# A change to a kernel

A Trainium2 kernel in Tile. Each change is traced through the code before it is run; then its result is given, and at the end why.

## The inputs

From the reference program:

~~~python
D_MODEL = 1024
BATCH = 1
SEQ = 2048
DEPTH = 1
DEC_BATCH = 1
DEC_SEQ = 32
PAST_LEN = 1024
CHUNK = 64
N_HEADS = 8
N_KV = 2
HEAD_DIM = 128
ATT_W = N_HEADS * HEAD_DIM
KV_W = N_KV * HEAD_DIM
ROT_FRAC = 4
ROPE_THETA = 500000.0
IDX_HEADS = 8
IDX_DIM = 64
TOPK_MAX = 256
CONV_W = 3
CONV_DIM = D_MODEL
Q_BLOCK = 128
EPS = 1e-6
SPLIT_SIZES = (ATT_W, KV_W, KV_W, ATT_W, IDX_HEADS * IDX_DIM, IDX_DIM, IDX_HEADS,
               CONV_DIM, CONV_DIM, CONV_DIM, CONV_DIM, D_MODEL, D_MODEL)
PROJ_W = 4 * ATT_W // 2 + 2 * KV_W + IDX_HEADS * IDX_DIM + IDX_DIM + IDX_HEADS + 4 * CONV_DIM + 2 * D_MODEL
kernel_name = "hybrid_streaming_dsa_shortconv_step"
_drawn_inputs = setup_inputs
def setup_inputs(seed: int = 0) -> dict:
    key = jax.random.key(seed)
    ks = jax.random.split(key, 20)
    f = jnp.float32
    nrm = lambda k, shape, s: jax.random.normal(k, shape, f) * s
    return {
        "x_prompt": nrm(ks[0], (BATCH, SEQ, D_MODEL), 1.0),
        "x_sample": nrm(ks[1], (DEC_BATCH, DEC_SEQ, D_MODEL), 1.0),
        "cache_k": nrm(ks[2], (DEC_BATCH, PAST_LEN, N_KV, HEAD_DIM), 1.0),
        "cache_v": nrm(ks[3], (DEC_BATCH, PAST_LEN, N_KV, HEAD_DIM), 1.0),
        "cache_idx_k": nrm(ks[4], (DEC_BATCH, PAST_LEN, IDX_DIM), 1.0),
        "state_conv": nrm(ks[5], (DEC_BATCH, CONV_W - 1, CONV_DIM), 1.0),
        "c_prompt": nrm(ks[6], (BATCH, D_MODEL), 1.0),
        "c_sample": nrm(ks[7], (DEC_BATCH, D_MODEL), 1.0),
        "w_ada": nrm(ks[8], (D_MODEL, 3 * D_MODEL), 0.5 * D_MODEL ** -0.5),
        "b_ada": nrm(ks[9], (3 * D_MODEL,), 0.01),
        "norm_g": 1.0 + nrm(ks[10], (D_MODEL,), 0.02),
        "w_in": nrm(ks[11], (D_MODEL, PROJ_W), D_MODEL ** -0.5),
        "q_norm_g": 1.0 + nrm(ks[12], (HEAD_DIM,), 0.02),
        "k_norm_g": 1.0 + nrm(ks[13], (HEAD_DIM,), 0.02),
        "conv_w": nrm(ks[14], (CONV_W, CONV_DIM), CONV_W ** -0.5),
        "w_pa": nrm(ks[15], (ATT_W, D_MODEL), ATT_W ** -0.5),
        "w_pb": nrm(ks[16], (CONV_DIM, D_MODEL), CONV_DIM ** -0.5),
        "w_out": nrm(ks[17], (D_MODEL, D_MODEL), D_MODEL ** -0.5),
    }
def setup_inputs(seed=0):
    import zlib
    import numpy as np
    out = dict(_drawn_inputs(seed))
    spreads = {}
    factors = {'cache_k': 7.457,
     'cache_v': 5.783,
     'cache_idx_k': 6.604,
     'state_conv': 2.8,
     'b_ada': 2.865,
     'q_norm_g': 8.0,
     'k_norm_g': 2.766}
    for name, (base, spread) in spreads.items():
        noise = np.random.default_rng([zlib.crc32(name.encode()), seed]).standard_normal(out[name].shape)
        drawn = base * np.exp(spread * noise) if base else spread * noise
        out[name] = __import__('jax').numpy.asarray(drawn.astype(out[name].dtype))
    for name, factor in factors.items():
        out[name] = (out[name] * factor).astype(out[name].dtype)
    return out
~~~

## The kernel

This version passes the check below. Parts that the changes do not touch are left out, as marked.

~~~python
import math
from contextlib import ExitStack
import numpy as np
import concourse.bass as bass
import concourse.tile as tile
from concourse import mybir
from concourse._compat import with_exitstack
F32 = mybir.dt.float32
F32R = mybir.dt.float32r
BF16 = mybir.dt.bfloat16
I32 = mybir.dt.int32
AF = mybir.ActivationFunctionType
# ... lines 13 to 16 left out
P = 128
D = 1024
KT = 8
# ... lines 20 to 27 left out
TB = 352
# ... lines 29 to 32 left out
TAKEN = -3.3e38
HUGE = 3.0e38
ROUNDS = 11
LATE = 4000
DVE_EVERY = 3
AHEAD = 3
EARLY = 300
FAST = 1.06
WAIT = 6.0
CQ, CK, CV, CZA, CQI, CKI, CWI = 0, 1024, 1280, 1536, 2560, 3072, 3136
CU, CBG, CCG, CZB, CGA, CGB = 3144, 4168, 5192, 6216, 7240, 8264
FCOL = (CCG, CU, CGA, CGB, CZB, CBG, CZA)
PAIRS = []
for _u in range(KT // 2):
    PAIRS += [("gg", _u, 2 * KT + _u), ("q", 2 * _u, 7 * KT + 2 * _u)]
for _ct in range(KT):
    _z = _ct // 2 % 2 + 4 * (_ct // 4)
    _mid = ("za", _z, 6 * KT + _z) if _ct % 2 else ("gg", KT // 2 + _ct // 2, 2 * KT + KT // 2 + _ct // 2)
# ... lines 51 to 58 stand in the diff
    for _c, _w in _cols:
        for _a in range(0, _w, P):
            TOFF[_c + _a] = _o
            _o += KT * min(P, _w - _a)
TCOLS = _o
SUMS_AT = (1, 4, 7, 10, 12, 15, 18, 20, 23, 26, 29, 32, 35)
class Env:
    def __init__(self, **kw):
        self.__dict__.update(kw)
def cuts(n, unit=P, most=4):
    k = n // unit
    parts = []
    m = -(-k // most)
    for i in range(m):
        parts.append((k // m + (1 if i < k % m else 0)) * unit)
    out, o = [], 0
    for w in parts:
        out.append((o, w))
        o += w
    return out
def weave(main, side, fast):
    tm = float(sum(c for c, _ in main)) or 1.0
    ts_ = float(sum(c for c, _ in side)) or 1.0
    done, j, acc = 0.0, 0, 0.0
    for c, f in main:
        f()
        done += c / tm
        while j < len(side) and (acc + 0.5 * side[j][0]) / ts_ <= done * fast:
            acc += side[j][0]
            side[j][1]()
            j += 1
    while j < len(side):
        side[j][1]()
        j += 1
@with_exitstack
def body(ctx, tc, x_prompt, x_sample, cache_k, cache_v, cache_idx_k, state_conv, c_prompt, c_sample,
# ... lines 95 to 97 left out
    V, S, G, T = nc.vector, nc.scalar, nc.gpsimd, nc.tensor
# ... lines 99 to 101 left out
    def nm(s):
        uid[0] += 1
        return f"{s}_{uid[0]}"
# ... lines 105 to 109 left out
    cp = ctx.enter_context(tc.tile_pool(name="cp", bufs=1))
# ... lines 111 to 146 left out
    wi = cp.tile([P, 17, 8], F32, name="wi")
# ... lines 148 to 162 left out
    def rsqrt_mean(dst, ss, n, width, tmp):
        V.tensor_scalar(tmp, ss, 1.0 / n, EPS, ALU.mult, ALU.add)
        G.tensor_tensor(dst, tmp, half[:tmp.shape[0], :width], ALU.pow)
    def split(hi, lo, src, eng=None):
        S.copy(hi, src)
        (eng or V).tensor_tensor(lo, src, hi.bitcast(F32), ALU.subtract)
    convw = vecs[:, 32:56].rearrange("p (j k) -> p j k", j=3)
    def idx_key(env, dst, off, src, n):
        d2 = env.small()
        G.tensor_copy(d2[:n, 0:64], src)
        G.tensor_copy(d2[:n, 64:128], src)
        def rest():
            pt = env.pst.tile([P, 512], F32, name=nm("pt"), tag="pt")
            T.transpose(pt[:, :n], d2[:n, :128], ident[:n, :n])
            hi = env.fp.tile([P, P], F32R, name=nm("kh"), tag="kh", bufs=1)
            S.copy(hi[:, :n], pt[:, :n])
            S.copy(dst[0:64, off:off + n], pt[0:64, :n])
            V.tensor_tensor(dst[64:128, off:off + n], pt[64:128, :n], hi[64:128, :n].bitcast(F32), ALU.subtract)
        return rest
    def index_steps(env, b, full):
# ... lines 183 to 189 left out
        steps = []
        def prep(g):
# ... lines 192 to 203 left out
            split(qh[:, :, :n], ql[:, :, :n], pt[:, :, :n])
            st["q", g] = qh, ql
        def head_weights():
# ... lines 207 to 209 left out
            for g in range(2):
                V.tensor_tensor(dw[:NS, P * g:P * g + P].rearrange("p (h q) -> p h q", h=4), ident[:NS, :NS].unsqueeze(1).to_broadcast([NS, 4, NS]),
                                wi[:NS, b, 4 * g:4 * g + 4].unsqueeze(2).to_broadcast([NS, 4, NS]), ALU.mult)
                T.transpose(pt[:, NS * g:NS * g + NS], dw[:NS, P * g:P * g + P], ident[:NS, :NS])
            V.tensor_copy(wt, pt[:, :2 * NS])
        def four(o, w):
# ... lines 216 to 218 left out
            for g in range(2):
                qh, ql = [x.rearrange("p h q -> p (h q)") for x in st["q", g]]
                pi = pst.tile([P, 512], F32, name=nm("pi"), tag="pt")
                T.matmul(pi[:, :w], qh, keys[:, o:o + w], start=True, stop=False)
                T.matmul(pi[:, :w], ql, keys[:, o:o + w], start=False, stop=True)
                r = small()
                S.activation(r[:, :w], pi[:, :w], AF.Relu)
                rs.append(r)
            st["r", o] = rs
        def summed(o, w):
            pi = psi.tile([P, 512], F32, name=nm("pi"), tag="pi")
            for g, r in enumerate(st.pop(("r", o))):
                T.matmul(pi[:NS, :w], st["w16"][:, NS * g:NS * g + NS], r[:, :w], start=(g == 0), stop=(g == 1))
            V.tensor_copy(st["sc"][:NS, o:o + w], pi[:NS, :w])
        def score(h, o, w):
# ... lines 234 to 238 left out
            pi = psi.tile([P, 512], F32, name=nm("pi"), tag="pi") if st["n"] % 3 == 0 else pst.tile([P, 512], F32, name=nm("pi"), tag="pt")
            T.matmul(pi[:n, :w], qh[:, h % 4, :n], keys[:, o:o + w], start=True, stop=False)
            T.matmul(pi[:n, :w], ql[:, h % 4, :n], keys[:, o:o + w], start=False, stop=True)
            S.activation(pi[:n, :w], pi[:n, :w], AF.Relu)
            if h == 0:
                V.tensor_scalar(sc[:n, o:o + w], pi[:n, :w], wi[:n, b, h:h + 1], None, ALU.mult)
            else:
                V.scalar_tensor_tensor(sc[:n, o:o + w], pi[:n, :w], wi[:n, b, h:h + 1], sc[:n, o:o + w], ALU.mult, ALU.add)
# ... lines 247 to 260 left out
        first = (0.7, lambda: prep(0))
# ... lines 262 to 273 left out
        if full:
            steps.insert(0, first)
# ... lines 276 to 285 left out
        def bracket():
# ... lines 287 to 290 left out
            S.activation(ga[:n, :l0], sc[:n, :l0], AF.Copy, accum_out=w[:n, 0:1])
            S.activation(ga[:n, :l0], sc[:n, :l0], AF.Square, accum_out=w[:n, 1:2])
            close()
            S.activation(ga[:n, :L], sc[:n, :L], AF.Sign, accum_out=w[:n, 56:57])
            S.activation(ga[:n, :L], ga[:n, :L], AF.Square, accum_out=w[:n, 57:58])
            G.tensor_scalar(w[:n, 2:4], w[:n, 0:2], 1.0 / l0, None, ALU.mult)
            G.tensor_tensor(w[:n, 4:5], w[:n, 2:3], w[:n, 2:3], ALU.mult)
            G.tensor_tensor(w[:n, 4:5], w[:n, 3:4], w[:n, 4:5], ALU.subtract)
            G.tensor_scalar(w[:n, 4:5], w[:n, 4:5], 0.0, None, ALU.max)
            G.tensor_tensor(w[:n, 5:6], w[:n, 4:5], rowc[:n, 1:2], ALU.pow)
# ... lines 301 to 304 left out
        def bisect(i):
            w = st["w"]
            t = w[:n, 6:7]
            if i % DVE_EVERY:
                S.activation(st["low"][:n, :L], st["sc"][:n, :L], AF.Sign, bias=t, scale=-1.0, accum_out=w[:n, 7:8])
# ... lines 310 to 314 left out
        def pick():
            w, sc, low = st["w"], st["sc"], st["low"]
            hi = w[:n, 9:10]
            V.tensor_tensor(hi, w[:n, 6:7], w[:n, 16 + ROUNDS:17 + ROUNDS], ALU.add)
            count(w[:n, 10:11], hi)
# ... lines 320 to 342 left out
            G.tensor_scalar(w[:n, 15:16], r, -4.0, None, ALU.add)
            G.tensor_tensor(w[:n, 15:16], w[:n, 15:16], w[:n, 15:16], ALU.mult)
            G.tensor_scalar(w[:n, 15:16], w[:n, 15:16], 16.5, None, ALU.is_gt)
            G.tensor_tensor(w[:n, 15:16], w[:n, 15:16], nz, ALU.mult)
            G.tensor_tensor(flag[:n], flag[:n], w[:n, 15:16], ALU.add)
# ... lines 348 to 353 left out
            S.activation(mb[:n, :L], low[:n, :L], AF.Copy, bias=NEG, scale=-NEG)
# ... lines 355 to 362 left out
        return first, steps, rest
    def differences(x, o, keep=lambda i: i):
        for d, p, q in ((o[0], x[0][1], x[0][0]), (o[1], x[1][1], x[0][1]), (o[2], x[1][1], o[0]), (o[3], x[1][0], o[2])):
            keep(G.tensor_tensor(d, p, q, ALU.subtract))
    def sample_pieces(src, dst, to, r0):
# ... lines 368 to 370 left out
        for k in range(2):
            G.tensor_copy(o[:, :, 2 * k:2 * k + 2, :], x[:, :, k, :, :])
# ... lines 373 to 375 left out
    def sample_steps(env):
        steps = []
        def group(g):
# ... lines 379 to 397 left out
            def logits(c):
# ... lines 399 to 405 left out
                S.copy(kt_[:, :n], pt[:, :n])
# ... lines 407 to 410 left out
            def softmax():
                w = st["w"]
                V.tensor_scalar(w[:, 3:4], w[:, 2:3], w[:, 6:7], -1.0, ALU.mult, ALU.mult)
                S.activation(st["s"], st["s"], AF.Exp, bias=w[:, 3:4], scale=w[:, 6:7], accum_out=w[:, 4:5])
                V.reciprocal(w[:, 5:6], w[:, 4:5])
                st["po"] = env.psi.tile([P, 512], F32, name=nm("po"), tag="pi")
            def weigh(c):
# ... lines 418 to 426 left out
                S.copy(p_[:m, :nj * P], pt[:m, :nj * P])
# ... lines 428 to 430 left out
            def close():
# ... lines 432 to 436 left out
                S.copy(a[:, 0:P], po[:, 0:P])
                V.tensor_tensor(a[:, 0:P], a[:, 0:P], po[:, P:2 * P], ALU.mult)
                store(a_s, a[:, 0:P].rearrange("p (h q) -> p h q", h=4))
            def gate():
# ... lines 441 to 443 left out
                G.tensor_tensor(z[:, 0:P], z[:, 0:P], z[:, P:2 * P], ALU.mult)
# ... lines 445 to 459 left out
    pst = pix.enter_context(tc.tile_pool(name="pst", bufs=2, space=PSUM))
    psi = pix.enter_context(tc.tile_pool(name="psi", bufs=1, space=PSUM))
# ... lines 462 to 470 left out
    def acc():
        return psm.tile([P, 512], F32, name=nm("pm"), tag="pm")
    with ExitStack() as p1:
        xp = p1.enter_context(tc.tile_pool(name="xp", bufs=1))
        wp = p1.enter_context(tc.tile_pool(name="wp", bufs=1))
# ... lines 476 to 482 left out
        def ada_load(i):
            src = w_ada[i].rearrange("p (k c) -> p k c", k=KT)
            k = ADA.index(i)
            if k == 7:
                ws = [xtile().rearrange("p (k c) -> p k c", k=4) for _ in range(2)]
# ... lines 488 to 507 left out
        def ada(i, pm, ws, hi, lo, pa):
            if hi is None:
                for kt in range(KT):
                    w = ws[0][:, kt, :] if len(ws) == 1 else ws[kt // 4][:, kt % 4, :]
                    T.matmul(pa[:4, :256], cs[:, kt, :].bitcast(F32), w, start=(kt == 0), stop=(kt == KT - 1))
            else:
                split(hi, lo, ws[0])
                for kt in range(KT):
                    T.matmul(pa[:4, :256], cs[:, kt, :], hi[:, kt, :], start=(kt == 0), stop=False)
                    T.matmul(pa[:4, :256], cs[:, kt, :], lo[:, kt, :], start=False, stop=(kt == KT - 1))
            row = ip.tile([P, 4, 2, 64], F32, name=nm("row"), tag="qd", bufs=2).rearrange("p a b c -> p (a b c)")
            V.tensor_copy(row[:4, :256], pa[:4, :256])
            for f in range(2):
                o = (i * 2 + f) * 4
                T.transpose(pm[:, o:o + 4], row[:4, f * P:(f + 1) * P], ident[:4, :4])
        def ada_bias(pm, f0, f1):
            pv_ = pm[:, 4 * f0:4 * f1].rearrange("p (f v) -> p f v", v=4)
            V.tensor_tensor(mod[:, f0:f1, :], pv_[:, :, 0:2], vecs[:, f0:f1].unsqueeze(2).to_broadcast([P, f1 - f0, 2]), ALU.add)
            V.tensor_tensor(mod[:, f0:f1, :], pv_[:, :, 2:4], mod[:, f0:f1, :], ALU.add)
# ... lines 527 to 533 stand in the diff
            V.tensor_copy(vecs, pt[:, :96])
            ct = small()[:, :16]
            S.activation(ct, vecs[:, 56:72], AF.Tanh, scale=0.5)
            V.scalar_tensor_tensor(ct, ct, 1.0, vecs[:, 56:72], ALU.add, ALU.mult)
            V.tensor_scalar(ct, ct, 0.5, None, ALU.mult)
            V.tensor_scalar(cg, ct.rearrange("p (v k) -> p v k", v=2), 0.25, None, ALU.mult)
            rows_of(cg.rearrange("p v k -> p (v k)"), small(), pt, 128, c_d)
            cv_ = ct.rearrange("p (v k) -> p k v", v=2)
            S.copy(cs[:, :, 0:2], cv_)
            V.tensor_tensor(cs[:, :, 2:4], cv_, cs[:, :, 0:2].bitcast(F32), ALU.subtract)
            pm = psi.tile([P, 512], F32, name=nm("pm"), tag="pi")
            for i in ADA:
                hl = (None, None)
                if 0 < ADA.index(i) < 6:
                    hl = [t[:, :, :256] for t in wtiles()]
                ada(i, pm, adaw[i], *hl, acc())
                if i > 3:
                    f = slice(2 * i - 8, 2 * i - 6)
                    ada_bias(pm, f.start, f.stop)
                    ada_bias(pm, 8 + f.start, 8 + f.stop)
# ... lines 554 to 570 left out
        def x_norm(j):
            if j in xraw:
                for (t, n, off), xt in zip(allp[j], xraw[j]):
                    sq = xp.tile([P, D], BF16, name=nm("sq"), tag="sq")
                    st = xp.tile([P, 4], F32, name=nm("st"), tag="st", bufs=4)
                    S.activation(sq[:n, :D], xt[:n, :D], AF.Square, accum_out=st[:n, 0:1])
# ... lines 577 to 579 left out
        def mk_h(j):
            pr, xs = allp[j], xnorm.pop(j)
            tot = sum(n for _, n, _ in pr)
# ... lines 583 to 585 left out
            for kt in range(KT):
                pt = pst.tile([P, 512], F32, name=nm("pt"), tag="pt") if kt % 3 < 2 or r0 == 0 else psi.tile([P, 512], F32, name=nm("pt"), tag="pi")
                for i, (t, n, _) in enumerate(pr):
# ... lines 589 to 593 left out
                split(hhi[:, kt, off:off + tot], hlo[:, kt, off:off + tot], f[:, :tot], eng=V if kt % 4 == 0 else G)
                if kt % 2:
                    store(h_d[kt - 1:kt + 1, :, r0:r0 + tot].rearrange("k p t -> p k t"), f2[:, :, :tot])
            x_load(j + 2)
            x_norm(j + 1)
        halved = {}
        def both(x, d, c0, tb):
            return x[:, :2 * tb].rearrange("p (h t) -> p h t", h=2), d.rearrange("p (h t) -> p h t", h=2)[:, :, c0:c0 + tb]
        def sums_load(ch, kt):
            t = ip.tile([P, SEQ], F32, name=nm("hv"), tag="sc", bufs=2)
            xs = halved[ch, kt] = t[:, 0:D], t[:, D:2 * D]
            for x, k in zip(xs, (kt, kt + 4)):
                tc.keep_in_program_order(load(*both(x, h_d[k], *CHUNKS[ch])))
        def block_sums(ch, kt):
            c0, tb = CHUNKS[ch]
            x1, x2 = halved.pop((ch, kt))
            a, b = slice(0, tb), slice(tb, 2 * tb)
            for o, p, q in ((x1[:, a], x1[:, b], x1[:, a]), (x1[:, b], x2[:, b], x1[:, b]),
                            (x2[:, b], x2[:, b], x1[:, a]), (x2[:, a], x2[:, a], x2[:, b])):
                tc.keep_in_program_order(V.tensor_tensor(o, p, q, ALU.subtract))
# ... lines 614 to 620 stand in the diff
                return
            r, o = [], 0
            for (c0, w) in wseq[i]:
                for a in range(0, w, P):
                    b_ = min(P, w - a)
                    rt = xp.tile([P, KT * P], F32, name=nm("wr"), tag="wr", bufs=3)[:, :KT * b_]
                    load(rt, w_t[:, TOFF[c0 + a]:TOFF[c0 + a] + KT * b_])
                    rt = rt.rearrange("p (k c) -> p k c", k=KT)
                    r.append((rt, o, b_))
                    o += b_
            wraw[i] = r
        def w_split(i):
            if i in wspl or i >= len(wseq):
# ... lines 634 to 643 stand in the diff
            hf = rot // 2
            base = 0 if rot == 32 else 32
            cosb = ropet[:n, t, base:base + hf].unsqueeze(1).unsqueeze(1).to_broadcast([n, h, 2, hf])
            sin = ropet[:n, t, base + hf:base + rot].unsqueeze(1).to_broadcast([n, h, hf])
            a = small()
            av = a[:n, 0:h * rot].rearrange("p (h d) -> p h d", h=h)
            bv = a[:n, 256:256 + h * rot].rearrange("p (h d) -> p h d", h=h)
            V.tensor_tensor(av.rearrange("p h (s d) -> p h s d", s=2), qn[:, :, 0:rot].rearrange("p h (s d) -> p h s d", s=2), cosb, ALU.mult)
            V.tensor_tensor(bv[:, :, 0:hf], qn[:, :, hf:rot], sin, ALU.mult)
            V.tensor_tensor(bv[:, :, hf:rot], qn[:, :, 0:hf], sin, ALU.mult)
            V.tensor_tensor(qn[:, :, 0:hf], av[:, :, 0:hf], bv[:, :, 0:hf], ALU.subtract)
            V.tensor_tensor(qn[:, :, hf:rot], av[:, :, hf:rot], bv[:, :, hf:rot], ALU.add)
        def norm_stage1(pm, n):
            sq = xp.tile([P, D], BF16, name=nm("sq"), tag="sq")
            st = xp.tile([P, 8], F32, name=nm("sn"), tag="sn", bufs=4)
            for h in range(2):
                S.activation(sq[:n, :P], pm[:n, h * P:(h + 1) * P], AF.Square, accum_out=st[:n, h:h + 1])
            rsqrt_mean(st[:n, 4:6], st[:n, 0:2], 128.0, 2, st[:n, 2:4])
            return st
        def norm_stage2(pm, sq, g, t, n):
            qn = small()
            for h in range(2):
                V.scalar_tensor_tensor(qn[:n, h * P:(h + 1) * P], pm[:n, h * P:(h + 1) * P], sq[:n, 4 + h:5 + h], g[:n], ALU.mult, ALU.mult)
# ... lines 667 to 672 stand in the diff
                now = pend[:]
                pend.clear()
# ... lines 675 to 681 stand in the diff
                r0 = t * P
                pm = acc()
                for kt in range(KT):
                    a, b_ = hhi[:, kt, off:off + n], hlo[:, kt, off:off + n]
                    T.matmul(pm[:n, :ncol], a, hi[:, kt, :ncol], start=(kt == 0), stop=False)
                    T.matmul(pm[:n, :ncol], a, lo[:, kt, :ncol], start=False, stop=False)
# ... lines 688 to 694 stand in the diff
                        qn = norm_stage2(pm, sq, gk, t, n)
                        dst = (k_p[0, r0:r0 + n] if t < NB else k_s[0]).rearrange("t h d -> t (h d)")
                        store(dst, qn[:n, :256])
                        store(k_d[r0:r0 + n, :], qn[:n, :256])
                    pend.append(fin)
                elif kind == "v":
                    vs = small()
                    S.copy(vs[:n, :256], pm[:n, :256])
                    S.dma_start((v_p[0, r0:r0 + n] if t < NB else v_s[0]).rearrange("t h d -> t (h d)"), vs[:n, :256])
# ... lines 704 to 719 stand in the diff
                        store(ki_d[r0:r0 + n, :], vs[:n, 256:320])
                        if t < NB:
                            pend.append(idx_key(env, kiT, r0, vs[:n, 256:320], n))
                        else:
                            pend.append(idx_key(env, kiS, PAST, vs[:n, 256:320], n))
                    pend.append(fin)
            def pair_ahead(i):
                if i + 2 < len(pairs):
                    mk_h(p0 + i + 2)
                if i == 1:
                    w_load(w0 + 2)
            for i, pr in enumerate(pairs):
                for pi in range(2):
                    for ti in range(2 * i, 2 * i + len(pr)):
                        steps.append((1.0, lambda pi=pi, ti=ti: chunk(pi, ti)))
                steps.append((0.3, lambda i=i: pair_ahead(i)))
            def third():
                w_split(w0 + 2)
                w_load(w0 + 3)
            steps.append((0.1, third))
            for pi in range(2, nw):
                for ti in range(len(tiles)):
                    steps.append((1.0, lambda pi=pi, ti=ti: chunk(pi, ti)))
            if first:
                for j in range(2):
                    at = len(steps) - (len(tiles) - 4 - 3 * j)
                    steps.insert(at, (0.3, lambda j=j: mk_h(p0 + len(pairs) + j)))
            else:
                at = {}
                for j in range(13):
                    at.setdefault(SUMS_AT[j], []).append(j)
                put = []
                for n, f in enumerate(steps):
                    put.append(f)
                    for j in at.get(n, ()):
                        if j < 12:
                            put.append((0.0, lambda c=divmod(j, 4): sums_load(*c)))
# ... lines 757 to 763 stand in the diff
                mb = ip.tile([P, SEQ], F32, name=nm("low"), tag="low").bitcast(BF16)
                V.memset(mb[:, :P * (b + 1)], 0.0)
                V.memset(mb[0:64, P * (b + 1) - 64:P * (b + 1)], NEG)
                store(m_d[b], mb[:, :P * (b + 1)])
        halves = []
        for hb in range(2):
            tiles = [(hb * 8 + i, P, i * P) for i in range(8)]
            if hb:
                tiles.append((NB, NS, 1024))
            halves.append((tiles, [tiles[i:i + 2] for i in range(0, len(tiles), 2)]))
        allp = halves[0][1] + halves[1][1]
        for hb, (tiles, pairs) in enumerate(halves):
            side = []
            if hb == 0:
                for i in ADA[1:5]:
                    adaw[i] = ada_load(i)
                x_load(0)
                x_norm(0)
                for i in ADA[5:7]:
                    adaw[i] = ada_load(i)
                w_load(0)
                adaw[ADA[7]] = ada_load(ADA[7])
                start()
                hhi = hp.tile([P, KT, 1056], F32R, name="hhi", tag="hhi")
                hlo = hp.tile([P, KT, 1056], F32R, name="hlo", tag="hlo")
                x_load(1)
                x_norm(1)
                mk_h(0)
                w_split(0)
                tables()
                w_load(1)
# ... lines 795 to 803 stand in the diff
                rest = {}
                for j in range(9):
                    if j < 8:
# ... lines 807 to 813 stand in the diff
        wx = p2.enter_context(tc.tile_pool(name="wx", bufs=1, reuse_waits="tile"))
        hps.append(p2.enter_context(tc.tile_pool(name="hpb", bufs=1, reuse_waits="tile")))
        pad(wx, "wx")
        pad(hps[1], "hpb")
        wraw, wsum, wop, bop = {}, {}, {}, {}
        def ev():
            return ep.tile([P, TB], F32, name=nm("ev"), tag="ev", bufs=7)
        PASSES = ((0, 1, 3), (4, 5), (2, 6))
        UNITS = [(ps, i) for ps in range(3) for i in range(NF)]
        def w_load(n):
            if n >= len(UNITS):
                return
            ps, i = UNITS[n]
            _, _, c = PAIRS[i]
            c1 = c + (1 if c >= 7 * KT else 2 if c >= 6 * KT else KT)
            if ps:
                r = wx.tile([P, 2, 512], F32, name=nm("wr"), tag="wr", bufs=2)
                if ps == 1:
                    load(r, w_f[c:c1 + 1:c1 - c, :, 512:1024].rearrange("a p c -> p a c"))
                else:
                    load(r, s_d[i].rearrange("p (a c) -> p a c", a=2))
                wraw[n] = dict(zip((("a2", "b2"), ("s1", "s4"))[ps - 1], (r[:, 0, :], r[:, 1, :])))
                return
            rs = []
            for cc in (c, c1):
                r = wx.tile([P, 2, 512], F32, name=nm("wr"), tag="wr", bufs=2)
                load(r, w_f[cc].rearrange("p (k c) -> p k c", k=2))
                rs += [r[:, 0, :], r[:, 1, :]]
            wraw[n] = dict(zip(("a1", "a2", "b1", "b2"), rs))
        def w_sums(n):
# ... lines 844 to 847 left out
            def total(key, x, y, op):
                st[key] = wx.tile([P, 512], F32, name=nm("ws"), tag="ws", bufs=4)
                G.tensor_tensor(st[key], x, y, op)
# ... lines 851 to 858 left out
        def w_piece(n, j):
# ... lines 860 to 864 left out
            hi = wx.tile([P, 512], F32R, name=nm("wo"), tag="wo", bufs=10)
            lo = wx.tile([P, 512], F32R, name=nm("wo"), tag="wo", bufs=10)
            split(hi, lo, src, eng=G)
            wop[n, k] = [t.rearrange("p (k c) -> p k c", k=4) for t in (hi, lo)]
        BTAG = {(0, 0): 0, (0, 1): 1, (0, 2): 2, (1, 0): 3, (1, 1): 4, (1, 2): 5, (3, 0): 6, (3, 1): 7, (3, 2): 8,
                (4, 0): 0, (4, 1): 1, (4, 2): 2, (5, 0): 3, (5, 1): 4, (5, 2): 5,
                (2, 0): 6, (2, 1): 0, (2, 2): 1, (6, 0): 2, (6, 1): 3, (6, 2): 4}
        def b_piece(k, ch):
            c0, tb = CHUNKS[ch]
            src, k0, hf = ((h_d, 0, 0), (t_d, 4, 1), (t_d, 0, 0), (t_d, 0, 1), (h_d, 4, 0), (t_d, 4, 0), (h_d, 4, 1))[k]
            tg = BTAG[k, ch]
            hi = hps[tg > 1].tile([P, 4, TB], F32R, name=nm("bh"), tag=f"bh{tg}")
            lo = hps[tg > 1].tile([P, 4, TB], F32R, name=nm("bl"), tag=f"bl{tg}")
            for kt in range(4):
                r = ev()
                load(r[:, :tb], src[k0 + kt, :, hf * HT + c0:hf * HT + c0 + tb])
                split(hi[:, kt, :tb], lo[:, kt, :tb], r[:, :tb])
            bop[k, ch] = (hi, lo)
        cvy = {}
        banks = {}
        def mm(n, k, ch, first):
            ps = acc() if first else banks.pop(ch)
            banks[ch] = ps
            tb = CHUNKS[ch][1]
            (wh, wl), (bh, bl) = wop[n, k], bop[k, ch]
            more = {} if first else {"skip_group_check": True}
            for kt in range(4):
                T.matmul(ps[:, :tb], wh[:, kt, :], bh[:, kt, :tb], start=(first and kt == 0), stop=False, **more)
                T.matmul(ps[:, :tb], wh[:, kt, :], bl[:, kt, :tb], start=False, stop=False, **more)
                T.matmul(ps[:, :tb], wl[:, kt, :], bh[:, kt, :tb], start=False, stop=(kt == 3), **more)
            return ps
        def keep(i, j, ch, ps):
# ... lines 897 to 900 left out
            else:
                S.copy(u[:, :tb], ps[:, :tb])
# ... lines 903 to 910 left out
        def fin(i, f, hf, ch, uu, ps, second):
            kind, ct, _ = PAIRS[i]
# ... lines 913 to 917 left out
            if kind == "q":
                query(ct, f, hf, ch, uu, ps, second)
                return
            if kind == "cu":
# ... lines 922 to 936 left out
                if last:
                    y = cvy["y"] = hps[1].tile([P, 4 * TB], F32, name=nm("y"), tag=("bl6", "bl5")[hf])
                    for (yo, co, n) in [(0, 0, npr)] + ([(npr, npr + 2, NS)] if hf else []):
                        S.mul(y[:, yo:yo + n], cv[:, co:co + n], convw[:, 0, ct:ct + 1])
# ... lines 941 to 950 left out
            if kind == "gg":
                S.activation(u[:, :tb], u[:, :tb], AF.Tanh, scale=0.5)
# ... lines 953 to 955 left out
            if kind == "za" or f == 0:
                th = wx.tile([P, 512], F32, name=nm("th"), tag="ws", bufs=4)
                S.activation(th[:, :tb], u[:, :tb], AF.Tanh, scale=0.5)
                V.scalar_tensor_tensor(u[:, :tb], th[:, :tb], 1.0, u[:, :tb], ALU.add, ALU.mult)
            if kind == "za":
# ... lines 961 to 973 left out
        def query(ct, f, hf, ch, uu, ps, second):
# ... lines 975 to 983 left out
            if ct == 0 and not second:
                S.activation(sg, u, AF.Square)
            else:
                S.activation(sq, u, AF.Square)
                V.tensor_tensor(sg, sg, sq, ALU.add)
            S.mul(u, u, vecs[:, 88 + ct + f:89 + ct + f])
            if ct == 0:
# ... lines 991 to 1000 left out
                G.tensor_tensor(x, a, sin, ALU.mult)
                G.tensor_tensor(y, b, sin, ALU.mult)
# ... lines 1003 to 1015 left out
        def factors(sg, t0):
# ... lines 1017 to 1021 left out
            G.tensor_tensor(ss[:104], ss[:104], half[:104, 0:1].to_broadcast([104, 80]), ALU.pow)
            store(r_d[t0:t0 + HT, :].rearrange("(j p) h -> p j h", p=104), ss[:104].rearrange("p (j h) -> p j h", h=8))
        def unit_steps(n):
# ... lines 1025 to 1027 left out
            def step(j, ch):
# ... lines 1029 to 1043 left out
                if j == 1 and ch == (1 if pss == 0 else 0):
                    w_load(n + 2)
# ... lines 1046 to 1058 left out
        w_load(0)
# ... lines 1060 to 1069 left out
        w_load(1)
# ... lines 1071 to 1073 left out
        for ps, blocks in enumerate(([16, 15, 14, 13, 12, 11, 10, 9, 8], [7, 6, 5], [4, 3, 2])):
            main, side = [], []
# ... lines 1076 to 1078 left out
            for k, (first, scores, rest) in enumerate(work):
                if k == 0:
                    side += [first, (WAIT, lambda: None)]
                side += scores
                if k + 1 < len(work):
                    rest.insert(ROUNDS // 2, work[k + 1][0])
                side += rest
            if ps == 2:
                side += sample
            weave(main, side, FAST)
# ... lines 1089 to 1097 left out
    def sum_steps(pool):
# ... lines 1099 to 1124 left out
        def unit(i):
            at = (i // 8, i // 4 % 2, i // 2 % 2)
            cols = slice(256 * (i % 2), 256 * (i % 2) + 256)
            st = {}
            def get():
                st["t"] = tile_()
                load(st["t"].rearrange("p (q c) -> p q c", q=4), w_q[at][:, :, cols])
            def add(o, p, q, op):
                w = st["t"].rearrange("p (q c) -> p q c", q=4)
                tc.keep_in_program_order(G.tensor_tensor(w[:, o, :], w[:, p, :], w[:, q, :], op))
            def put():
                store(o_d[at][:, :, cols], st["t"].rearrange("p (q c) -> p q c", q=4))
# ... lines 1137 to 1141 left out
        steps = [(0.0, units[0][0])]
        for i, (_, ops, put) in enumerate(units):
# ... lines 1144 to 1148 left out
    def attention(shared=None, aside=()):
        aside = list(aside)
        sums = []
        with ExitStack() as p2:
# ... lines 1153 to 1158 left out
            else:
                sp = p2.enter_context(tc.tile_pool(name="sp", bufs=2))
                pst = p2.enter_context(tc.tile_pool(name="pst2", bufs=3, space=PSUM))
# ... lines 1162 to 1185 left out
            def k_pair(j, kt_=None):
# ... lines 1187 to 1191 left out
                split(khi[:, :, j * P:(j + 2) * P], klo[:, :, j * P:(j + 2) * P], pt.rearrange("p (g s) -> p g s", g=2))
            def v_pair(j, vt=None):
                vt = pair_in(v_d, j, vt)
                split(vhi[:, j:j + 2, :], vlo[:, j:j + 2, :], vt.rearrange("p (j c) -> p j c", j=2))
# ... lines 1196 to 1198 left out
            turn = [0]
            def block(b):
# ... lines 1201 to 1206 left out
                def prep(qs=None):
                    mk = st["mk"] = mks.pop() if mks else (ke, kp)[turn[0] % 2].tile([P, SEQ], BF16, name=nm("mk"), tag=f"mk{turn[0] % 2}")
                    for g in range(2):
                        if g == 0:
                            load(mk[:, :L], m_d[b])
                            st["r"] = rts[:, turn[0] % 2, :]
# ... lines 1213 to 1218 left out
                        pool = (sp, aq)[turn[0] % 2]
                        qh = pool.tile([P, 4, P], F32R, name=nm("qh"), tag="qh", bufs=2)
                        ql = pool.tile([P, 4, P], F32R, name=nm("ql"), tag="ql", bufs=2)
                        split(qh, ql, q.rearrange("p (h q) -> p h q", h=4))
                        st["q", g] = (qh, ql)
                    turn[0] += 1
                def qk(pr):
# ... lines 1226 to 1232 left out
                    for i in range(2):
# ... lines 1234 to 1259 left out
                        S.activation(sm[:, :L], sm[:, :L], AF.Exp, bias=sc[:, 16 + i:17 + i], scale=r, accum_out=sc[:, 18 + i:19 + i])
                    V.reciprocal(sc[:, 20:22], sc[:, 18:20])
                    st[pr] = (sms, sc)
                def pv(pr):
                    sms, sc = st.pop(pr)
                    po = pso.tile([P, 512], F32, name=nm("po"), tag="pi")
                    g = pr // 2
                    rr = ap_.tile([P, 4], F32R, name=nm("rr"), tag="rr")
                    G.tensor_copy(rr[:, 0:2], sc[:, 20:22])
                    G.tensor_tensor(rr[:, 2:4], sc[:, 20:22], rr[:, 0:2].bitcast(F32), ALU.subtract)
                    dg = ap_.tile([P, 2, 256], F32R, name=nm("dg"), tag="dg")
                    for k in range(2):
                        G.tensor_tensor(dg[:, k, :].rearrange("p (i q) -> p i q", i=2), ident.unsqueeze(1).to_broadcast([P, 2, P]),
                                        rr[:, 2 * k:2 * k + 2].bitcast(F32).unsqueeze(2).to_broadcast([P, 2, P]), ALU.mult)
                    for j0 in range(0, nj, 2):
# ... lines 1275 to 1282 left out
                        split(th[:, :w], tl[:, :w], pt[:, :w])
# ... lines 1284 to 1298 left out
                    G.tensor_tensor(ps_[:, 4:6, :], ps_[:, 1:4:2, :], ps_[:, 0:2, :], ALU.subtract)
                    G.tensor_tensor(ps_[:, 6, :], ps_[:, 3, :], ps_[:, 4, :], ALU.subtract)
                    G.tensor_tensor(ps_[:, 7, :], ps_[:, 2, :], ps_[:, 6, :], ALU.subtract)
# ... lines 1302 to 1321 left out
            total = sum(c for c, _ in sums)
# ... lines 1323 to 1343 left out
            for _, f in sums:
                f()
    def outputs():
        with ExitStack() as p3:
            oa = p3.enter_context(tc.tile_pool(name="oa", bufs=1, reuse_waits="tile"))
            ob = p3.enter_context(tc.tile_pool(name="ob", bufs=1, reuse_waits="tile"))
            oc = p3.enter_context(tc.tile_pool(name="oc", bufs=1, reuse_waits="tile"))
            pss = [p3.enter_context(tc.tile_pool(name=f"ps3{i}", bufs=4, space=PSUM, reuse_waits="tile")) for i in range(2)]
            TQ = 384
            GROUPS = [(0, 384, 0), (768, 384, 0), (1536, 256, 16)]
# ... lines 1354 to 1356 left out
            STEPS = [(g, jb, j) for g in range(3) for jb in "bam" for j in range(7)]
# ... lines 1358 to 1360 left out
            wraw, wop, xop, quads, outs, gts, resid, turn = {}, {}, {}, {}, {}, {}, {}, [0, 0]
            def acc(i):
                return pss[i].tile([P, 512], F32, name=nm("ps"), tag="ps")
            def osplit(hi, lo, src, keep):
                S.copy(hi, src)
                ins = V.tensor_tensor(lo, src, hi.bitcast(F32), ALU.subtract)
# ... lines 1367 to 1372 left out
            def w_load(n):
                if n >= len(STEPS):
                    return
                g, jb, j = STEPS[n]
                summed, at = WSRC[KS[j] if j < 7 else 7]
                for i in range(2):
                    r = wraw[n, i] = oa.tile([P, 2, 512], F32, name=nm("rw"), tag="rw", bufs=4)
                    load(r, (o_d if summed else w_q)[MAT[jb], i, :, :, at, :].rearrange("h p c -> p h c"))
            def w_split(n):
                if n >= len(STEPS):
                    return
                wop[n] = []
                for i in range(2):
                    t = turn[0] % 4
                    turn[0] += 1
                    hi, lo = [(oa, oc)[t // 2].tile([P, 4, 256], F32R, name=nm(x), tag=f"{x}{t}") for x in ("wh", "wl")]
                    osplit(hi, lo, wraw.pop((n, i)).rearrange("p h (k c) -> p (h k) c", k=2), STEPS[n][1:] == ("m", 1))
                    wop[n].append((hi, lo))
# ... lines 1391 to 1421 left out
            def x_split(n):
# ... lines 1423 to 1427 left out
                t = turn[1] % 3
                turn[1] += 1
                pool = ob if t == 0 else oc
                pad(pool, (id(pool), t, 0))
                hi, lo = [pool.tile([P, 4, TQ], F32R, name=nm(x), tag=f"{x}{t}") for x in ("xh", "xl")]
                pad(pool, (id(pool), t, 1))
                osplit(hi[:, :, :tb], lo[:, :, :tb], src[:, :, :tb], (jb, j) == ("m", 1))
                xop[n] = hi, lo
# ... lines 1436 to 1438 left out
            def gate_load(u):
                if u < 2 * KT:
                    gws[u] = xtile(), xtile()
                    G.dma_start(gws[u][0], w_g[u // 2, :, 512 * (u % 2):512 * (u % 2) + 512])
# ... lines 1443 to 1464 left out
            def evict(g, jb, j, i, ps, w):
                if j < 3:
                    f, hf = ((0, 0), (0, 1), (1, 0))[j]
                    S.copy(out(g, jb, f, hf)[:, i, :w], ps[:, :w])
# ... lines 1469 to 1472 left out
            def by_gate(g, t, hf, i, dst, src):
                _, np_, ns = GROUPS[g]
# ... lines 1475 to 1478 left out
            def gated(g, jb, j):
# ... lines 1480 to 1482 left out
                if jb == "a":
# ... lines 1484 to 1488 left out
                    _, np_, ns = GROUPS[g]
                    if ns:
                        to = (slice(None), slice(4 * f, 4 * f + 4), slice(ns * hf, ns * hf + ns))
                        split(smh[to], sml[to], a[:, :, np_:tb])
            def bank(j, i, first):
                if first:
                    banks[BANK[j], i] = acc(BANK[j])
                return banks[BANK[j], i]
            def feature_step(n):
# ... lines 1498 to 1500 left out
                first = j in (0, 3, 4)
                more = {} if first else {"skip_group_check": True}
                for i in range(4):
                    ps = bank(j, i, first)
                    wh, wl = wop[n][i // 2]
                    wc = slice(i % 2 * P, i % 2 * P + P)
                    for kt in range(4):
                        T.matmul(ps[:, :tb], wh[:, kt, wc], xh[:, kt, :tb], start=(first and kt == 0), stop=False, **more)
                        T.matmul(ps[:, :tb], wh[:, kt, wc], xl[:, kt, :tb], start=False, stop=False, **more)
                        T.matmul(ps[:, :tb], wl[:, kt, wc], xh[:, kt, :tb], start=False, stop=(kt == 3), **more)
# ... lines 1511 to 1517 left out
            def sample_part(n, f, first, last):
                g, jb, j = STEPS[n]
                kh = {0: 0, 3: 1, 7: 0, 6: 1}[j]
                if first:
                    sbank[f] = acc(1 - f)
                ps = sbank[f]
                for i, (wh, wl) in enumerate(wop[n]):
                    c = slice(256 * i, 256 * i + 256)
                    for kt in range(4):
                        a, b = smh[:, 4 * kh + kt, :], sml[:, 4 * kh + kt, :]
                        T.matmul(ps[:NS, c], a, wh[:, kt, :], start=(first and kt == 0 and i == 0), stop=False, skip_group_check=True)
                        T.matmul(ps[:NS, c], a, wl[:, kt, :], start=False, stop=False, skip_group_check=True)
                        T.matmul(ps[:NS, c], b, wh[:, kt, :], start=False, stop=(kt == 3), skip_group_check=True)
# ... lines 1531 to 1538 left out
            def rows(n, i, q):
                g, _, j = STEPS[n]
# ... lines 1541 to 1543 left out
            def rows_load(n):
                g, jb, j = STEPS[n]
                if jb == "m" and 2 < j < 7:
                    resid[n] = [xtile() for _ in range(GROUPS[g][1] // P)]
# ... lines 1548 to 1550 left out
            def token_step(n):
# ... lines 1552 to 1560 left out
                first = j in (0, 3, 4)
# ... lines 1562 to 1564 left out
                for c in range(2):
                    wh, wl = wop[n][c]
                    cc = slice(256 * c, 256 * c + 256)
                    for i in range(nt):
                        ps = bank(j, i, first and c == 0)
                        tk = slice(i * P, i * P + P)
                        for kt in range(4):
                            T.matmul(ps[:, cc], xh[:, kt, tk], wh[:, kt, :], start=(first and kt == 0 and c == 0), stop=False, skip_group_check=True)
                            T.matmul(ps[:, cc], xh[:, kt, tk], wl[:, kt, :], start=False, stop=False, skip_group_check=True)
                            T.matmul(ps[:, cc], xl[:, kt, tk], wh[:, kt, :], start=False, stop=(kt == 3), skip_group_check=True)
# ... lines 1575 to 1577 left out
                        if j > 2:
# ... lines 1579 to 1581 left out
                            for q in range(2):
                                (G.dma_start if n + 1 < len(STEPS) else store)(y_p[0][rows(n, i, q)], o[64 * q:64 * q + 64])
                if ns and j in (0, 3):
                    sample_part(n, 0, j == 0, j == 3)
            w_load(0)
            x_load(0)
            w_split(0)
            x_split(0)
            for n in (1, 2):
                x_load(n)
                w_load(n)
# ... lines 1593 to 1597 left out
            for n, (g, jb, j) in enumerate(STEPS):
# ... lines 1599 to 1601 left out
                if not m0:
                    w_split(n + 1)
                    x_split(n + 1)
                if jb == "a" and j == 5:
                    w_split(n + 2)
                    x_split(n + 2)
                w_load(n + 3)
# ... lines 1609 to 1627 left out
    def general():
        with ExitStack() as pg:
            ip = pg.enter_context(tc.tile_pool(name="gip", bufs=1))
            psi = pg.enter_context(tc.tile_pool(name="gpsi", bufs=1, space=PSUM))
            pst = pg.enter_context(tc.tile_pool(name="gpst", bufs=3, space=PSUM))
# ... lines 1633 to 1646 left out
            for b in range(2, 17):
                for _, f in index_steps(env, b, True):
                    f()
            steps, gates = sample_steps(env)
            for f in [f for _, f in steps] + gates:
# ... lines 1652 to 1668 left out
def _consts():
    pos = np.concatenate([np.arange(SEQ), PAST + np.arange(NS)]).astype(np.float32)
    cols = []
    for rot in (32, 16):
# ... lines 1673 to 1675 left out
        cols += [np.cos(ang), np.sin(ang)]
    table = np.concatenate(cols, axis=1).astype(np.float32)
# ... lines 1678 to 1681 left out
    rots = np.stack([np.tile(t.T, (8, 1)) for t in cols[:2]]).astype(np.float32)
    heads = np.kron(np.eye(8), np.ones((16, 1)))
    return {"rope": table, "rots": rots, "ident": np.concatenate([np.eye(P), heads], axis=1).astype(np.float32), "rows": rows}
def _chunks(w):
    cols = np.concatenate([np.asarray(w)[:, c:c + D] for c in FCOL] + [np.asarray(w)[:, QCOL]], axis=1)
    return cols.reshape(KT, P, 8 * KT, P).transpose(2, 1, 0, 3).reshape(8 * KT, P, KT * P)
# ... lines 1688 to 1697 left out
def _pieces(w):
    w, parts = np.asarray(w).reshape(KT, P, -1).transpose(1, 0, 2), []
    for _, cols in TOK:
        for c, n in cols:
# ... lines 1702 to 1704 left out
def kernel(**inputs):
# ... lines 1706 to 1719 left out
    for name, a in src.items():
        a = np.ascontiguousarray(a)
        arrays[f"in_{name}_dram"] = a
        args.append(nc.dram_tensor(f"in_{name}_dram", a.shape, mybir.dt.from_np(a.dtype), kind="ExternalInput").ap())
    for i, shape in enumerate(_OUTS):
        args.append(nc.dram_tensor(f"out_{i}_dram", shape, F32, kind="ExternalOutput").ap())
# ... lines 1726 to 1729 left out
~~~

## The check

Each version is built for the chip and then run in the instruction-level simulator with its race detector on. The run must end, and the outputs must be finite and agree with the reference within bounds. A version can fail by a data race, a semaphore race, a deadlock, NaN or inf, wrong values, a read of memory that it has not written, or a refusal by the build. The simulator fills memory that was never written with NaN and refuses most reads of bytes that still belong to an earlier tile. Tile gives a tile its slot at its first write; tiles of one tag take their slots in the order in which the code first writes them, while other ready work may be reordered; a deadlock over slots is found when the kernel is built.

## Change 1, to the kernel above

~~~diff
--- before.py
+++ after.py
@@ -51,8 +51,8 @@
     PAIRS += [("cu", _ct, _ct), _mid, ("zb", _ct, 4 * KT + _ct)]
 PAIRS[-2:] = PAIRS[:-3:-1]
 NF = len(PAIRS)
-TOK = [("i0", [(CQI, 256), (CWI, 8)]), ("i1", [(CQI + 256, 320)]), ("k", [(CK, 256)])]
-TOK += [("v", [(CV, 256)])]
+TOK = [("k", [(CK, 256)]), ("v", [(CV, 256)]), ("i0", [(CQI, 256)]), ("i1", [(CQI + 256, 328)])]
+TWICE = 2
 QCOL = [CQ + 128 * _h + 16 * _t + _i for _t in range(KT) for _h in range(8) for _i in range(16)]
 TOFF, _o = {}, 0
 for _, _cols in TOK:
@@ -527,7 +527,7 @@
         turn = [0]
         def wtiles():
             turn[0] += 1
-            return [wp.tile([P, KT, 320], F32R, name=nm(tg), tag=f"{tg}{turn[0] % 2}") for tg in ("wh", "wl")]
+            return [wp.tile([P, KT, 336], F32R, name=nm(tg), tag=f"{tg}{turn[0] % 2}") for tg in ("wh", "wl")]
         def start():
             pt = pst.tile([P, 512], F32, name=nm("pt"), tag="pt")
             T.transpose(pt[:, :96], raw, ident[:96, :96])
@@ -614,7 +614,7 @@
             for x, k in ((x1, kt), (x2, kt + 4)):
                 store(*both(x, t_d[k], c0, tb)[::-1])
         nw = len(TOK)
-        wseq = [c for _, c in TOK] * 2
+        wseq = [c for _, c in TOK + TOK[:TWICE]]
         wraw, wspl = {}, {}
         def w_load(i):
             if i in wraw or i >= len(wseq):
@@ -634,10 +634,12 @@
                 return
             hi, lo = wtiles()
             for k, (rt, o, w) in enumerate(wraw.pop(i)):
-                split(hi[:, :, o:o + w], lo[:, :, o:o + w], rt, eng=G if i % nw < 2 and k == 1 else V)
+                split(hi[:, :, o:o + w], lo[:, :, o:o + w], rt, eng=G if i < nw and k == 1 else V)
             wspl[i] = (hi, lo)
-        def w_ahead(i):
+        def w_ahead(i, full):
             w_load(i + 1)
+            if full:
+                return
             w_split(i + 1)
             w_load(i + 2)
         def rope_apply(qn, h, rot, t, n):
@@ -667,6 +669,7 @@
             rope_apply(qn[:n, :256].rearrange("p (h d) -> p h d", h=2), 2, 32, t, n)
             return qn
         def tok_steps(tiles, pairs, w0, p0, first):
+            kinds = TOK if first else TOK[TWICE:] + TOK[:TWICE]
             pend = []
             steps = []
             def flush():
@@ -675,7 +678,7 @@
                 for f in now:
                     f()
             def chunk(pi, ti):
-                kind, cols = TOK[pi]
+                kind, cols = kinds[pi]
                 hi, lo = wspl[w0 + pi]
                 ncol = sum(w for _, w in cols)
                 t, n, off = tiles[ti]
@@ -688,7 +691,7 @@
                     T.matmul(pm[:n, :ncol], b_, hi[:, kt, :ncol], start=False, stop=(kt == KT - 1))
                 flush()
                 if ti == 1 and pi > 1:
-                    w_ahead(w0 + pi)
+                    w_ahead(w0 + pi, first and pi == nw - 1)
                 if kind == "k":
                     sq = norm_stage1(pm, n)
                     def fin():
@@ -704,16 +707,16 @@
                     S.dma_start(v_d[r0:r0 + n, :], vs[:n, :256])
                 elif kind == "i0":
                     vs = small()
-                    S.copy(vs[:n, :264], pm[:n, :264])
+                    S.copy(vs[:n, :256], pm[:n, :256])
                     def fin():
-                        V.tensor_copy(wi[:n, t, :], vs[:n, 256:264])
                         rope_apply(vs[:n, :256].rearrange("p (h d) -> p h d", h=4), 4, 16, t, n)
                         store(qi_d[r0:r0 + n, 0:256], vs[:n, :256])
                     pend.append(fin)
                 else:
                     vs = small()
-                    S.copy(vs[:n, :320], pm[:n, :320])
+                    S.copy(vs[:n, :328], pm[:n, :328])
                     def fin():
+                        V.tensor_copy(wi[:n, t, :], vs[:n, 320:328])
                         rope_apply(vs[:n, :320].rearrange("p (h d) -> p h d", h=5), 5, 16, t, n)
                         store(qi_d[r0:r0 + n, 256:512], vs[:n, :256])
                         store(ki_p[0, r0:r0 + n] if t < NB else ki_s[0], vs[:n, 256:320])
@@ -757,7 +760,8 @@
                         if j:
                             put.append((0.1, lambda c=divmod(j - 1, 4): block_sums(*c)))
                 steps = put
-            steps.append((0.1, flush))
+            for _ in range(2):
+                steps.append((0.1, flush))
             return steps
         def early_masks():
             for b in range(2):
@@ -795,9 +799,6 @@
                 w_split(1)
                 mk_h(1)
             else:
-                w_split(nw)
-                w_load(nw + 1)
-                w_split(nw + 1)
                 side.append((1, early_masks))
                 ck = ip.tile([P, 8, 64], F32, name="ck", tag="qd", bufs=2)
                 load(ck, cache_idx_k[0].rearrange("(j p) d -> p j d", p=P))
@@ -807,7 +808,7 @@
                         side.append((0.3, lambda j=j: rest.update({j: idx_key(env, kiS, j * P, ck[:, j, :], P)})))
                     if j:
                         side.append((0.3, lambda j=j: rest.pop(j - 1)()))
-            weave(tok_steps(tiles, pairs, hb * nw, 4 * hb, hb == 0), side, FAST)
+            weave(tok_steps(tiles, pairs, hb * TWICE, 4 * hb, hb == 0), side, FAST)
     with ExitStack() as p2:
         ep = p2.enter_context(tc.tile_pool(name="ep", bufs=1, reuse_waits="tile"))
         hps = [p2.enter_context(tc.tile_pool(name="hpa", bufs=1, reuse_waits="tile"))]
~~~

### Trace

1. The diff, hunk by hunk.
   - `TOK` is reordered to k, v, i0, i1. The 8 `CWI` columns move from i0 (264 to 256) to the end of i1 (320 to 328). `TWICE = 2` is new.
   - `wtiles` gives [P, 8, 336] in place of 320, under tags wh0, wh1, wl0, wl1.
   - `wseq` has 6 entries in place of 8.
   - `w_split` picks G by `i < nw and k == 1`. `w_ahead` takes `full`, which stops it before the split.
   - `kinds` rotates the kinds for the second half, and `chunk` reads `kinds[pi]`.
   - The i0 chunk copies 256 columns. The i1 chunk copies 328 and writes `wi`.
   - `flush` is appended twice.
   - The second half's opening splits go away, and its `w0` is `hb * TWICE`.

2. Column map. CQI+256 = 2816, and 2816+328 = 3144 = CU. The range therefore holds 256 query columns, 64 key columns from CKI = 3072 and 8 from CWI = 3136. In `vs` that is 0:256, 256:320 and 320:328, and `wi[:n, t, :]` reads `vs[:n, 320:328]`. `rope_apply` touches only `:320`, so it cannot disturb the weights. This matches.

3. Packing. `TOFF` is built by `for _a in range(0, _w, P)` with `KT * min(P, _w - _a)`. For i1 the pieces start at 2816, 2944 and 3072 with widths 128, 128 and 72. `w_load` uses the same cuts and the same `TOFF[c0 + a]`, with `KT * 72 = 576` columns. The total is 256+256+256+328 = 1096, as it was with 264+320+256+256, so `TCOLS` is unchanged. `_pieces` walks the same `TOK`; its inner lines are left out. Nothing printed disagrees.

4. Does each `wspl` index hold the kind that `chunk` expects? `wseq` is 0 k, 1 v, 2 i0, 3 i1, 4 k, 5 v. First half: w0 = 0 and `kinds = TOK`, giving 0..3. Second half: w0 = 2 and `kinds` = i0, i1, k, v, giving indices 2, 3, 4, 5. Every kind meets its own weights.

5. Are tiles 2 and 3 still intact in the second half? `turn` is raised once per `wtiles` call. `0 < ADA.index(i) < 6` makes five calls, so `turn` is 5 after `start()`. Splits 0..5 take turns 6..11 and tags 0, 1, 0, 1, 0, 1. Tag 0 holds index 2 until split 4 asks for it, and tag 1 holds index 3 until split 5. In the first half at pi=2, ti=1, `w_ahead(2, False)` skips load 3 (already in `wraw`), splits 3 and loads 4. At pi=3, ti=1, `w_ahead(3, True)` finds 4 loaded and returns. Split 4 is thus not written there. Its first call is `third()` of the second half, after all pi=0 and pi=1 chunks, the last users of indices 2 and 3. Split 5 comes at pi=2, ti=1. The early `return` keeps split 4 behind those reads in the code, so nothing asks for their slots early.

6. Are splits made before use? Splits 0 and 1 precede the first weave. Split 2 is in `third()`, ahead of pi=2, and split 3 comes at pi=2, ti=1, ahead of pi=3. Load 4 is done in the first half and `pair_ahead(1)` repeats it harmlessly through `if i in wraw`. `third()` splits 4 and loads 5. `w_ahead(4, False)` splits 5, and `w_load(6)` returns at `i >= len(wseq)`. At pi=3, `w_ahead(5, False)` returns everywhere. The removed opening splits of the second half have no remaining reader.

7. Can the three `wr` slots deadlock? Piece counts are 2, 2, 2, 3, 2, 2. Load 3 takes three tiles while the two of index 2 may still be held, but their `split` is issued earlier in `third()` and needs only tag 0 weights, whose index 0 readers are all earlier matmuls. Load 4 follows split 3. Its two tiles wait into the second half for split 4, while no other `wr` tile is requested before split 4. Load 5 comes after split 4. Every wait points back in program order.

8. Deferred work. In the first half the last chunk is now i1 on tile 7. Its `fin` appends `idx_key(...)`'s `rest` to `pend` while `flush` is running over `now`, so one flush would leave `rest` for tile 7 undone and `kiT` columns 896:1024 unwritten. `for _ in range(2)` runs it in the second flush. In the second half v ends the list and appends nothing, so the extra flush is empty. Closed by that loop.

9. Do long i1 runs hold more `small` tiles? At chunk t+2 the flush runs `rest` t, then `fin` t+1, which makes its `a` and `d2`; `vs` t+2 follows. Live across a step are one `vs` and one `d2`, the same depth as two consecutive i1 chunks gave in the pair order. `mk_h` inserted inside the run sees the same pending pair that `pair_ahead` saw before. Widths reach 336 in `rope_apply` scratch (256 + 5*16), and `small` tiles take score strips of `:w` and the v copy, so 328 lies within what `rope_apply` already needs.

10. Early overwrite of `hhi`? With 8 tiles, `at = len(steps) - 4` puts `mk_h(4)` after ti=3 of pi=3. It writes columns 0:256, whose first-half tiles 0 and 1 are done. `mk_h(5)` goes before the last chunk and writes 256:512, tiles 2 and 3, also done. The two flushes are appended afterwards, so the counts are not shifted. `SUMS_AT` indexes a list of 18+5+1+18 = 42 steps, also unshifted.

11. First use of the k path moves earlier. `gk`, `ropet` and `half` must now be ready by the first k flush. `tables()` is called before the weave, and `half` already serves `rsqrt_mean`; the lines that load `gk` are left out, but nothing printed places a load between the first pairs and pi=2. The `sn` and `pm` tiles have one deferred `fin` at a time, since the next chunk flushes it.

12. Legality. A 328-column fp32 output is 1312 bytes, inside one 2 KiB bank, as the Trainium skill's PSUM page asks of a matmul. `hi[:, kt, :328]` fits 336. The G subtract reads two SBUF tiles and writes SBUF; PSUM stays with S and V. `wi` is written by V from SBUF for each t = 0..16, all before index scoring in the next phase.

13. Space. Each weight tile grows 16*8*4 = 512 bytes per partition, four tiles 2 KiB. The pools' total cannot be formed from the printed lines, so this small growth stays an open, minor risk.

14. Weighing. No step found a fault. The riskiest new access is the second half reading `wspl[2]` and `wspl[3]` left from the first half; `if full: return` keeps split 4 from asking for tag 0 before those reads. The unflushed `rest` of tile 7 is closed by the double flush. Only the 2 KiB of growth is unresolved. The forecast is a pass.

Verdict before the run: it passes the check (chance of passing: 85 in 100).

### Result

The version passed the check. It also gave the right result on a Trainium2 chip.

## Why change 1 passed

A near version read memory that it had not written, or went out of bounds:

~~~text
RuntimeError: Attempt to read data for sbuf tensor kiT_140 (id: 24) accessed memory that's partially uninitialized
~~~

From that version to this one:

~~~diff
--- before.py
+++ after.py
@@ -761,5 +761,6 @@
                             put.append((0.1, lambda c=divmod(j - 1, 4): block_sums(*c)))
                 steps = put
-            steps.append((0.1, flush))
+            for _ in range(2):
+                steps.append((0.1, flush))
             return steps
         def early_masks():
~~~

It could most easily have broken in the last key tile of the first half. Under `kinds = TOK` the run now ends on i1, whose key preparation is deferred twice: `fin` goes into `pend`, and running it appends the closure returned by `idx_key(env, kiT, r0, ...)`. `flush` copies `now = pend[:]` and clears `pend` first, so a closure appended during a flush waits for the next one.

After the chunk of tile 7, `pend` holds tile 6's closure and tile 7's `fin`. The first closing flush runs both and leaves tile 7's closure; the second runs it, writing `kiT` columns 896 to 1023. `pend` is local to `tok_steps`, so no later call could run it.

The near version has one `steps.append((0.1, flush))`. Its message, `kiT_140` "partially uninitialized", fits exactly that missing strip; it names no reading instruction, so the reader is likely the index-score matmul on `keys`. The deciding rule is in the code: one flush runs only what was pending when it began. In the older order v came last, and the k and v chunks flushed everything i1 had left. The early request for the tag 0 weight slot is separately held off by `if full: return`.

The trace in hindsight. The forecast was right. Step 8 decided it: it names the closure left undone, `kiT` columns 896:1024, and the loop that runs it, and the near version's message bears this out. The recounts hold: 16 to 18 chunk steps per weight pair, 42 steps in the second half, piece counts 2, 2, 2, 3, 2, 2, and tags 0, 1, 0, 1, 0, 1. Step 9 rested on the `small` pool and step 11 on the loading of `gk`, both left out; step 13 could not form its total. The pass settles that the space fits and that these raised no fault in the simulator; the result on the chip was right as well.

To carry over. When a reordering makes a different kind of work come last, count how many times its work is deferred in all, the first deferral included, and check that the closing flushes are at least that many.
